# A change to a kernel

A Trainium2 kernel in raw Bass. Each change is traced through the code before it is run; then its result is given, and at the end why.

## The inputs

From the reference program:

~~~python
D_MODEL = 1024
BATCH = 1
SEQ = 128
DEPTH = 2
DEC_BATCH = 1
DEC_SEQ = 256
PAST_LEN = 128
GRID_W = 64
N_MIXERS = 2
N_HYENA_LAYERS = (DEPTH + 1) // 2
N_ATTN_LAYERS = DEPTH // 2
SHORT_CONV = 3
FILTER_HIDDEN = 64
N_BANDS = 16
POS_EMB_DIM = 1 + 2 * N_BANDS
DECAY_TARGET = 1e-2
FAST_DECAY_PCT = 0.3
SLOW_DECAY_PCT = 1.5
N_HEADS = 16
HEAD_DIM = D_MODEL // N_HEADS
WIN_ROWS = 8
WIN_COLS = 16
Q_BLOCK = 128
N_GROUPS = 4
EXPERTS_PER_GROUP = 4
N_EXPERTS = N_GROUPS * EXPERTS_PER_GROUP
TOP_K = 2
D_EXPERT = 512
DEEPNORM_ALPHA = (2 * DEPTH) ** 0.25
DEEPNORM_BETA = (8 * DEPTH) ** -0.25
LN_EPS = 1e-5
kernel_name = 'hybrid_hyena_natten_hmoe_diffusion_step'
~~~

The reference program's inputs, by name, type and shape:

~~~text
x_prompt: float32 [1, 128, 1024]
x_sample: float32 [1, 256, 1024]
cache_k: float32 [1, 1, 16, 128, 64]
cache_v: float32 [1, 1, 16, 128, 64]
c: float32 [1, 1024]
c_ctx: float32 [1024]
w_ada: float32 [2, 1024, 6144]
b_ada: float32 [2, 6144]
ln_g: float32 [2, 2, 1024]
ln_b: float32 [2, 2, 1024]
hy_w_in: float32 [1, 1024, 3072]
hy_b_in: float32 [1, 3072]
hy_conv_w: float32 [1, 3, 3072]
hy_conv_b: float32 [1, 3072]
hy_f_w1: float32 [1, 33, 64]
hy_f_b1: float32 [1, 64]
hy_f_w2: float32 [1, 64, 64]
hy_f_b2: float32 [1, 64]
hy_f_w3: float32 [1, 64, 2048]
hy_f_freq: float32 [1, 64]
hy_decay: float32 [1, 2048]
hy_d: float32 [1, 1024]
hy_w_out: float32 [1, 1024, 1024]
hy_b_out: float32 [1, 1024]
na_w_qkv: float32 [1, 1024, 3072]
na_b_qkv: float32 [1, 3072]
na_rpb: float32 [1, 16, 15, 31]
na_w_out: float32 [1, 1024, 1024]
na_b_out: float32 [1, 1024]
moe_w_group: float32 [2, 1024, 4]
moe_b_group: float32 [2, 4]
moe_w_expert: float32 [2, 1024, 16]
moe_b_expert: float32 [2, 16]
moe_w_up: float32 [2, 16, 1024, 1024]
moe_w_down: float32 [2, 16, 512, 1024]
~~~

## The kernel

This version passes the check below. Parts that the changes do not touch are left out, as marked.

~~~python
import math
from contextlib import ExitStack
import numpy as np
import concourse.bass as bass
from concourse import mybir
D = 1024
KT = D // 128
PROMPT, SAMPLE = 128, 256
TOK = PROMPT + SAMPLE
TT = TOK // 128
COND = [0, 1, 1]
DEPTH = 2
HEADS, DH = 16, 64
# ... lines 14 to 24 left out
ALPHA = (2 * DEPTH) ** 0.25
LN_EPS = 1e-5
PAD = TOK + 3
SEQ_AT = [(0, PROMPT, 1), (PROMPT, TOK, PROMPT + 2)]
# ... lines 29 to 52 stand in the diff
    return min(2 * n + 2, 2 * count - 1)
V_ADA, V_CC, V_CS, V_BQK = 0, 96, 104, 112
V_BIN, V_CW, V_CB = 128, 152, 224
DFT_COLS = 2560
# ... lines 57 to 59 left out
def shape_constants():
# ... lines 61 to 67 left out
    cp, sp = tables(PROMPT)
    dft = np.concatenate([tiles(cs), tiles(ss), tiles(cs.T / SAMPLE), tiles(ss.T / SAMPLE),
                          cp, sp, cp.T / PROMPT, sp.T / PROMPT], axis=1).astype(np.float32)
# ... lines 71 to 95 left out
def build(nc, A, y_prompt, y_sample, new_k, new_v):
# ... lines 97 to 101 left out
    with ctx:
        origin = (nc.sbuf_base + 31) // 32 * 32
        def at(name, shape, offset, dt=f32):
            return nc.alloc_sbuf_tensor_at(name, shape, dt, offset=origin + offset)
        RA = RING * 16384
        RX0 = RA + 12288 + 12384
        RTOK = RX0 + 12384
        RK = RTOK + 12288
        RM = RK + 24576
# ... lines 111 to 125 left out
        gath = at("gath", [128, 2, TT, D], RA)
# ... lines 127 to 142 left out
        rows = at("rows", [128, 3, D], RK)
# ... lines 144 to 146 left out
        dft = at("dft", [128, DFT_COLS], RM)
        tmp = at("tmp", [128, 2, 512], RM + 10240)
# ... lines 149 to 173 left out
        idx = at("idx", [128, 2, TT], RM + 4128, i32)
        pos = at("pos", [128, TT, 16], RM + 4160)
        wk = at("wk", [128, 2, TT], RM + 4352)
        xg = at("xg", [128, KT, SLOT_TOK], RM + 5888)
        sa = at("sa", [128, 4, SLOT_TOK], RM + 9984)
        he = at("he", [128, 4, SLOT_TOK], RM + 12032)
        xraw = at("xraw", [SLOT_TOK, D], RK + 12288)
        ysb = at("ysb", [SLOT_TOK, D], RK + 16384)
        arow = at("arow", [2, 2, 512], RA + 12288)
        o = RS
        x = at("x", [128, TT, D], o); o += 12288
        gate = at("gate", [128, 2, D], o); o += 8192
        ident = at("ident", [128, 128], o); o += 512
        VT = at("VT", [128, 248], o); o += 992
        mod = [at(f"mod{l}", [128, 48, 2], o + 384 * l) for l in range(2)]; o += 768
        scond = at("scond", [128, KT, 2], o); o += 64
        cols = at("cols", [128, 8], o); o += 32
        band = at("band", [128, GRID_W], o); o += 256
# ... lines 192 to 198 stand in the diff
        credit = at("credit", [128, 8], o); o += 32
        assert origin + o <= nc.sbuf_usable_end, (origin + o, nc.sbuf_usable_end)
        ps = [ctx.enter_context(nc.psum_tensor(f"bank{i}", [128, 512], f32)) for i in range(8)]
        slots = nc.dram_tensor("slots", [(MAX_BLOCKS + 2) * SLOT_TOK, D], f32).ap()
        def sem(name):
            return ctx.enter_context(nc.semaphore(name))
        w_loaded = [sem(f"w_loaded{r}") for r in range(RING)]
        expert_done = [sem(f"expert_done{l}") for l in range(DEPTH)]
        group_ready = sem("group_ready")
        evacuated = [sem(f"evacuated{b}") for b in range(8)]
        first_in, x_in, filt_in, rows_in, moe_in, att_in, dft_in = (
            sem(n) for n in ("first_in", "x_in", "filt_in", "rows_in", "moe_in", "att_in", "dft_in"))
        scond_ready, mod_ready, cond_cols = sem("scond_ready"), sem("mod_ready"), sem("cond_cols")
        marg_ready, mh_ready, decay_ready, taps_ready = (
# ... lines 213 to 219 stand in the diff
            sem(n) for n in ("s_ready", "max_ready", "p_ready", "t_ready", "pt_ready", "pv_done", "o_evac", "bm_ready"))
        kv_out = sem("kv_out")
        zero_ready, zeros_out = sem("zero_ready"), sem("zeros_out")
        all_stored = sem("all_stored")
        blocks_done = sem("blocks_done")
        y_out = sem("y_out")
        moe_sems = []
# ... lines 227 to 233 stand in the diff
        def wait_weights(eng, i):
            eng.wait_ge(w_loaded[i % RING], 16 * (i // RING + 1))
        def wait_group(eng, g):
            eng.wait_ge(group_ready, g + 1)
        def wait_evacuated(eng, g):
            eng.wait_ge(evacuated[g % 8], g // 8 + 1)
        def wait_all_evacuated(eng, end):
            for g in range(end - 8, end):
                wait_evacuated(eng, g)
# ... lines 243 to 256 stand in the diff
            def wait_slot_free(i):
                j = i - RING
                if j < 0:
                    return
                for l in range(DEPTH):
                    m = W_AT[f"moe{l}"]
                    if m <= j < m + MOE_W:
                        sp.wait_ge(expert_done[l], (j - m) // 3 + 1)
                        return
                sp.wait_ge(group_ready, last_group(j) + 1)
            def load(i, src, k):
                wait_slot_free(i)
                sp.dma_start(w_view(i, k, 4096 // k), src.rearrange("(k p) n -> p k n", p=128)
                             ).then_inc(w_loaded[i % RING], 16)
            def experts(l):
                up, down = A["moe_w_up"][l], A["moe_w_down"][l]
                first = W_AT[f"moe{l}"]
                def piece(i, src, k, n, value):
                    sp.dma_start(w_view(i, k, n), src.rearrange("o (k p) n -> p (o k) n", p=128)
                                 ).then_inc(w_loaded[i % RING], 16)
                def expert(e, i0, free):
                    for c in range(3):
                        free(c)
                        src = (up[bass.ds(e, 1), :, c * FE:(c + 1) * FE] if c < 2 else down[bass.ds(e, 1), :, :])
                        piece(i0 + c, src, 8 if c < 2 else 4, 512 if c < 2 else 1024, None)
                for e in range(2):
                    expert(e, first + 3 * e, lambda c, e=e: wait_slot_free(first + 3 * e + c))
                with sp.Fori(1, EXPERTS // 2) as p:
                    for half in range(2):
                        expert(2 * p + half, first + 3 * half,
                               lambda c, half=half: sp.wait_ge(expert_done[l], 2 * p + half - 1) if c == 0 else None)
            sp.wait_ge(first_in, 128)
            for s in range(ADA_W):
                load(W_AT["ada0"] + s, A["w_ada"][0][:, s * 512:(s + 1) * 512], 8)
            for s in range(IN_W):
# ... lines 292 to 309 stand in the diff
                return pool.dma_start(dst, bass.AP(src.tensor, src.offset, [[0, 128], [1, n]]))
            pool.dma_start(feat[:], A["k_feat"]).then_inc(filt_in, 16)
# ... lines 312 to 318 left out
            pool.dma_start(dft[:], A["k_dft"]).then_inc(dft_in, 16)
            pool.dma_start(band[:], A["k_band"]).then_inc(dft_in, 16)
            pool.dma_start(tmp[0:1, :, :].rearrange("p a n -> p (a n)"), A["hy_d"]).then_inc(dft_in, 16)
            nc.gpsimd.memset(gate[:, 0, :], 0.0).then_inc(zero_ready, 1)
            pool.wait_ge(zero_ready, 1)
            pool.wait_ge(mod_ready, 1)
            pool.dma_start(slots.rearrange("(a p) d -> p a d", p=128),
                           gate[:, 0, :].unsqueeze(1).to_broadcast([128, (MAX_BLOCKS + 2) * SLOT_TOK // 128, D])
                           ).then_inc(zeros_out, 16)
            def load_rows(l, which, bias):
                if bias is not None:
                    row_to_all(rows[:, 0, :], bias, D).then_inc(rows_in, 16)
                row_to_all(rows[:, 1, :], A["ln_g"][l, which], D).then_inc(rows_in, 16)
# ... lines 332 to 338 stand in the diff
                row_to_all(br[:, 4:20], A["moe_b_expert"][l], 16).then_inc(moe_in, 16)
                pool.dma_start(mc[:], A["k_moe"]).then_inc(moe_in, 16)
# ... lines 341 to 344 left out
                for k in range(2):
                    for t in range(TT):
                        nc.gpsimd.indirect_dma_start(
                            out=slots[:, :], out_offset=bass.IndirectOffsetOnAxis(ap=idx[:, k, t:t + 1], axis=0),
                            in_=tok[:, t, :], in_offset=None).then_inc(S["slots_filled"], 16)
# ... lines 350 to 364 stand in the diff
                pool.dma_start(rpb[i * GRID_W:(i + 1) * GRID_W, :, :],
                               bass.AP(src.tensor, first, [[1, GRID_W], [RPB_H, HEADS], [1, RPB_WIN]])).then_inc(att_in, 16)
# ... lines 367 to 373 left out
            for n in range(2 * HEADS):
# ... lines 375 to 378 left out
                nc.gpsimd.tensor_tensor(
                    bm[:, n % 4, :].rearrange("p (r c) -> p r c", c=GRID_W),
                    bass.AP(win.tensor, win.offset, [list(win.ap[0]), [-RPB_C, ROWS], [-1, GRID_W]]),
                    band[:].unsqueeze(1).to_broadcast([128, ROWS, GRID_W]), ALU.add).then_inc(bm_ready, 1)
# ... lines 383 to 387 left out
        def _(pe):
            def bank(g):
                if g >= 8:
                    wait_evacuated(pe, g - 8)
                return ps[g % 8]
            def mm(out, lhsT, rhs, first=True, last=True):
                return nc.tensor.matmul(out, lhsT, rhs, start=first, stop=last)
            def ada(l, seg):
# ... lines 396 to 402 stand in the diff
                        for k in range(KT):
                            last = mm(out[0:2, :], scond[:, k, :], w[:, k, :], k == 0, k == KT - 1)
                        last.then_inc(group_ready, 1)
                    if n >= 1:
                        out = bank(G_AT[name] + ada_col(n - 1, count))
                        wait_evacuated(pe, G_AT[name] + ada_row(n - 1))
                        for f in range(4):
                            last = nc.tensor.transpose(out[:, 2 * f:2 * f + 2],
                                                       arow[:, (first + n - 1) % 2, f * 128:(f + 1) * 128],
                                                       ident[0:2, 0:2])
                        last.then_inc(group_ready, 1)
            def gates(name, l, first_col):
                for c in range(2):
                    for h in range(2):
                        g = G_AT[name] + 2 * c + h
                        out = bank(g)
# ... lines 419 to 422 left out
            def transpose_tiles(name, src, count):
                for j in range(count):
                    out = bank(G_AT[name] + j)
# ... lines 426 to 428 left out
            def to_tokens(name, src):
                for t in range(TT):
                    for h in range(2):
                        out = bank(G_AT[name] + 2 * t + h)
# ... lines 433 to 443 left out
            mm(bank(G_AT["mlp"])[0:FH, 0:TOK], fw1[:], feat[:]).then_inc(group_ready, 1)
            pe.wait_ge(mh_ready, 1)
            mm(bank(G_AT["mlp"] + 1)[0:FH, 0:TOK], fw2[:], mh1[:]).then_inc(group_ready, 1)
# ... lines 447 to 479 left out
            for s in range(IN_W):
# ... lines 481 to 483 left out
                for f in range(4):
                    out = bank(G_AT["in"] + 4 * s + f)
# ... lines 486 to 489 left out
            to_tokens("ut", lambda j, t: uT[:, j, TILE_AT[t]:TILE_AT[t] + 128])
            wait_all_evacuated(pe, G_AT["dft"])
            spectrum("dft", tok, tok)
            pe.wait_ge(Y_ready, 6)
            for j in range(KT):
                out = bank(G_AT["inv"] + j)
                js = slice(j * 128, (j + 1) * 128)
# ... lines 497 to 501 left out
                        last = mm(out[:, 128:TOK], Y[:, 1 + q, r, js], (Ci, Si)[r][:, q, :], n == 0, n == 3)
                        n += 1
# ... lines 504 to 515 stand in the diff
            def moe(l):
                S = moe_sems[l]
# ... lines 518 to 524 stand in the diff
                out = bank(G_AT[f"logit{l}"])
                for t in range(TT):
# ... lines 527 to 529 left out
                if l == 0:
                    ada(1, 1)
                pe.wait_ge(M_ready, l + 1)
                out = bank(G_AT[f"rank{l}"])
# ... lines 534 to 539 left out
                    last = mm(out[:, 48:64], ones, Msel[:, u, :], u == 0, u == TT - 1)
                last.then_inc(group_ready, 1)
                to_tokens(f"tok{l}", lambda j, t: hT[:, j, t * 128:(t + 1) * 128])
                if l == 0:
                    ada(1, 2)
                wait_all_evacuated(pe, G_AT["ada1c"] + 6 if l == 0 else G_AT["tok1"] + 6)
                pe.wait_ge(nb_ready, l + 1)
                first = W_AT[f"moe{l}"]
                def flip_block():
                    for k in range(KT):
                        last = nc.tensor.transpose(ps[(0, 5)[k // 4]][:, (k % 4) * 128:(k % 4 + 1) * 128],
# ... lines 551 to 554 left out
                with pe.Fori(0, EXPERTS // 2) as p:
                    for half in range(2):
                        i0 = first + 3 * half
                        nb = pe.value_load(NBi[0:1, bass.ds(2 * p + half, 1)], min_val=1, max_val=MAX_NB)
                        base = pe.value_load(NBi[0:1, bass.ds(2 * p + half + 16, 1)], min_val=0, max_val=MAX_BLOCKS)
# ... lines 560 to 562 left out
                        wa, wb, wd = w_view(i0, 8, 512), w_view(i0 + 1, 8, 512), w_view(i0 + 2, 4, 1024)
# ... lines 564 to 579 left out
                                last.then_inc(S[f"y{h}_ready"], 1)
                        mm(ps[7][:, 0:2], ident[:], ident[:, 0:2]).then_inc(expert_done[l], 1)
# ... lines 582 to 590 stand in the diff
                i = W_AT["qkv"] + s
                wait_weights(pe, i)
                w = w_view(i, 8, 512)
                for f in range(4):
                    out = bank(G_AT["qk"] + 4 * s + f)
# ... lines 596 to 598 left out
            for h in range(2):
                i = W_AT["qkv"] + 4 + h
                wait_weights(pe, i)
                w = w_view(i, 8, 512)
                for t in range(TT):
                    out = bank(G_AT["v"] + TT * h + t)
# ... lines 605 to 639 left out
            def weigh(u):
# ... lines 641 to 646 left out
                hs = slice(h * DH, (h + 1) * DH)
# ... lines 648 to 663 left out
            wait_all_evacuated(pe, G_AT["out1"])
# ... lines 665 to 667 left out
        def _(act):
# ... lines 669 to 681 left out
            def ada(l, seg, from_=0, to=ADA_W + 1):
                name, first, count = ADA_SEG[l][seg]
                for n in range(from_, min(to, count + 1)):
                    if n < count:
                        g = G_AT[name] + ada_row(n)
                        wait_group(act, g)
                        nc.scalar.activation(arow[:, (first + n) % 2, :], ps[g % 8][0:2, :], ACT.Copy
                                             ).then_inc(evacuated[g % 8], 1)
                    if n >= 1:
                        g = G_AT[name] + ada_col(n - 1, count)
                        f = 4 * (first + n - 1)
                        wait_group(act, g)
                        nc.scalar.activation(mod[l][:, f:f + 4, :].rearrange("p f c -> p (f c)"), ps[g % 8][:, 0:8],
                                             ACT.Copy).then_inc(evacuated[g % 8], 1)
            ada(0, 0)
# ... lines 697 to 701 left out
            for t in range(TT):
                nc.scalar.activation(decay[:, t, :], dabs[:], ACT.Exp, scale=cols[:, t:t + 1]).then_inc(decay_ready, 1)
            act.wait_ge(taps_ready, 1)
            for n in range(12):
# ... lines 706 to 708 left out
                nc.scalar.activation(K[:, q, r, h * 512:(h + 1) * 512], ps[g % 8][:, :], ACT.Copy).then_inc(evacuated[g % 8], 1)
            def modulate_odd(name, l, shift, scale):
                for j in range(1, KT, 2):
                    g = G_AT[name] + j
                    wait_group(act, g)
                    for c, (a, b) in enumerate(((0, PROMPT), (PROMPT, TOK))):
                        last = nc.scalar.activation(hT[:, j, a:b], ps[g % 8][:, a:b], ACT.Identity,
                                                    bias=mod[l][:, shift + j, c:c + 1], scale=mod[l][:, scale + j, c:c + 1])
                    last.then_inc(evacuated[g % 8], 1)
# ... lines 718 to 720 left out
            for n in range(24):
# ... lines 722 to 725 left out
                for a, b, at_ in SEQ_AT:
                    last = nc.scalar.activation(zt[:, n % 2, at_:at_ + b - a], ps[g % 8][:, a:b], ACT.Identity,
                                                bias=VT[:, V_BIN + n:V_BIN + n + 1])
                last.then_inc(evacuated[g % 8], 1)
            act.wait_ge(z_used, 24)
            act.wait_ge(u_ready, 1)
            for n in range(6):
                g = G_AT["ut"] + n
# ... lines 734 to 749 stand in the diff
                act.wait_ge(ex_ready, l + 1)
                nc.scalar.activation(ex[:], ex[:], ACT.Exp).then_inc(ex_done, 1)
                for n in range(6):
                    g = G_AT[f"tok{l}"] + n
                    wait_group(act, g)
                    nc.scalar.activation(tok[:, n // 2, (n % 2) * 512:(n % 2 + 1) * 512], ps[g % 8][:, :], ACT.Copy
                                         ).then_inc(evacuated[g % 8], 1)
                if l == 0:
                    ada(1, 2)
                act.wait_ge(S["flip_ready"], 1)
                nc.scalar.activation(xg[:, 4:8, :].rearrange("p k s -> p (k s)"), ps[5][:, :], ACT.Copy).then_inc(S["xg_ready"], 1)
# ... lines 761 to 763 left out
                with act.Fori(0, total) as b:
# ... lines 765 to 768 left out
                    nc.scalar.activation(xg[:, 4:8, :].rearrange("p k s -> p (k s)"), ps[5][:, :], ACT.Copy).then_inc(S["xg_ready"], 1)
                    act.dma_start(xraw[:], slots[bass.ds(b * SLOT_TOK + 2 * SLOT_TOK, SLOT_TOK), :]).then_inc(S["xraw_in"], 16)
                    act.wait_ge(S["y1_ready"], b + 1)
                    act.wait_ge(S["y_stored"], b * 16 + 16)
                    nc.scalar.activation(ysb[:, 512:1024], ps[4][0:SLOT_TOK, :], ACT.Copy).then_inc(S["ysb1_ready"], 1)
                    act.wait_ge(S["ysb0_ready"], b + 1)
                    act.wait_ge(S["ysb1_ready"], b + 1)
                    act.dma_start(slots[bass.ds(b * SLOT_TOK, SLOT_TOK), :], ysb[:]).then_inc(S["y_stored"], 16)
                nc.scalar.activation(credit[:, 3:4], ident[:, 0:1], ACT.Copy).then_inc(blocks_done, 1)
# ... lines 778 to 784 stand in the diff
            for j in range(KT):
                g = G_AT["qk"] + KT + j
                wait_group(act, g)
                nc.scalar.activation(kT[:, j, :], ps[g % 8][:, 0:TOK], ACT.Identity,
                                     bias=VT[:, V_BQK + KT + j:V_BQK + KT + j + 1]).then_inc(evacuated[g % 8], 1)
# ... lines 790 to 793 left out
            for h in range(2):
                g = G_AT["kout"] + h
                wait_group(act, g)
                nc.scalar.activation(kctxT[:, 4 * h:4 * h + 4, :].rearrange("p j t -> p (j t)"), ps[g % 8][:, :], ACT.Copy
                                     ).then_inc(evacuated[g % 8], 1)
            for h in range(2):
                g = G_AT["kctx"] + h
                wait_group(act, g)
                nc.scalar.activation(kst[:, h * 512:(h + 1) * 512], ps[g % 8][:, :], ACT.Copy).then_inc(evacuated[g % 8], 1)
# ... lines 803 to 814 left out
            def flipped(u):
# ... lines 816 to 819 left out
                nc.scalar.activation(PT[:, u % 2, 0:n], ps[3 + u % 2][:, 0:n], ACT.Copy).then_inc(pt_ready, 1)
# ... lines 821 to 828 left out
        def _(dve):
            v = nc.vector
            steps = [0]
            def link(ins):
                steps[0] += 1
                ins.then_inc(dve_step, 1)
                dve.wait_ge(dve_step, steps[0])
            for g, n in ((0, 128), (1, 120)):
                wait_group(dve, g)
                last = v.tensor_copy(VT[:, 128 * g:128 * g + n], ps[g][:, 0:n])
                last.then_inc(evacuated[g], 1)
# ... lines 840 to 843 left out
            def ada(l):
                name, _, count = ADA_SEG[l][-1]
                wait_all_evacuated(dve, G_AT[name] + 2 * count)
                link(v.tensor_tensor(mod[l][:], mod[l][:], VT[:, V_ADA + 48 * l:V_ADA + 48 * l + 48].unsqueeze(2
                                     ).to_broadcast([128, 48, 2]), ALU.add))
                link(v.tensor_scalar_add(mod[l][:, 8:16, :], mod[l][:, 8:16, :], 1.0))
                v.tensor_scalar_add(mod[l][:, 32:40, :], mod[l][:, 32:40, :], 1.0).then_inc(mod_ready, 1)
                dve.wait_ge(mod_ready, l + 1)
            dve.wait_ge(filt_in, 144)
            v.scalar_tensor_tensor(out=dabs[:], in0=dabs[:], scalar=-1.0, in1=dabs[:], op0=ALU.mult, op1=ALU.max).then_inc(dabs_ready, 1)
# ... lines 854 to 859 left out
            for n in range(2):
                g = G_AT["mlp"] + n
                wait_group(dve, g)
                v.tensor_scalar(marg[:], ps[g % 8][0:FH, 0:TOK], fcol[:, n:n + 1], fcol[:, 2:3], ALU.add, ALU.mult
                                ).then_inc(evacuated[g % 8], 1)
# ... lines 865 to 870 left out
            for t in range(TT):
                dve.wait_ge(decay_ready, t + 1)
                for h in range(2):
                    hs = slice(h * 512, (h + 1) * 512)
                    g = G_AT["filt"] + 4 * t + 2 * h
                    for d in range(2):
                        wait_group(dve, g + d)
                        v.tensor_tensor(ftmp[:, d, :], ps[(g + d) % 8][:, :],
                                        decay[:, t, d * D + h * 512:d * D + (h + 1) * 512], ALU.mult
                                        ).then_inc(evacuated[(g + d) % 8], 1)
# ... lines 881 to 888 left out
            v.tensor_tensor(hsum[0:1, 1, :], hsum[0:1, 1, :], skip, ALU.add).then_inc(taps_ready, 1)
            dve.wait_ge(taps_ready, 1)
            def gates(name):
                for n in range(4):
                    g = G_AT[name] + n
                    wait_group(dve, g)
                    v.tensor_copy(gate[:, n // 2, (n % 2) * 512:(n % 2 + 1) * 512], ps[g % 8][:, :]).then_inc(evacuated[g % 8], 1)
            def modulate_even(name, l, shift, scale):
                for j in range(0, KT, 2):
# ... lines 898 to 902 left out
                    last.then_inc(evacuated[g % 8], 1)
# ... lines 904 to 909 left out
            for n in range(24):
# ... lines 911 to 914 left out
                W = PAD - 2
# ... lines 916 to 919 left out
                dst = (x0T[:, j, 1:1 + W], uT[:, j, 1:1 + W], a[:, 1:1 + W])[part]
                v.scalar_tensor_tensor(out=dst, in0=z[:, 2:2 + W], scalar=tap[2], in1=a[:, 1:1 + W],
                                       op0=ALU.mult, op1=ALU.add).then_inc(z_used, 1)
                dve.wait_ge(z_used, n + 1)
                if part == 2:
                    ins = v.tensor_tensor(uT[:, j, 1:1 + W], uT[:, j, 1:1 + W], a[:, 1:1 + W], ALU.mult)
                    if j == KT - 1:
                        ins.then_inc(u_ready, 1)
                    else:
                        link(ins)
            for n in range(6):
                q, h = divmod(n, 2)
                hs = slice(h * 512, (h + 1) * 512)
                gc = G_AT["dft"] + 2 * n
# ... lines 934 to 936 left out
                link(v.tensor_tensor(Y[:, q, 0, hs], uc[:, :], K[:, q, 0, hs], ALU.mult))
                v.tensor_tensor(Y[:, q, 1, hs], uc[:, :], K[:, q, 1, hs], ALU.mult).then_inc(evacuated[gc % 8], 1)
                link(v.tensor_tensor(tmp[:, 0, :], us[:, :], K[:, q, 1, hs], ALU.mult))
                v.tensor_tensor(tmp[:, 1, :], us[:, :], K[:, q, 0, hs], ALU.mult).then_inc(evacuated[(gc + 1) % 8], 1)
                wait_evacuated(dve, gc)
                wait_evacuated(dve, gc + 1)
                link(v.tensor_tensor(Y[:, q, 0, hs], Y[:, q, 0, hs], tmp[:, 0, :], ALU.subtract))
                v.tensor_tensor(Y[:, q, 1, hs], Y[:, q, 1, hs], tmp[:, 1, :], ALU.add).then_inc(Y_ready, 1)
                dve.wait_ge(Y_ready, n + 1)
            for j in range(KT):
                g = G_AT["inv"] + j
                wait_group(dve, g)
# ... lines 949 to 987 stand in the diff
                link(v.reduce_max(mx[:, 7, :], sc4[:], AX))
                link(v.tensor_tensor(dst, sc4[:], mx[:, 7, :].unsqueeze(2).to_broadcast([128, TT, 4]), ALU.is_equal))
            def moe(l):
# ... lines 991 to 996 left out
                v.tensor_tensor(Lg[:], ps[g % 8][:, 0:60].rearrange("p (t n) -> p t n", t=TT),
                                br[:].unsqueeze(1).to_broadcast([128, TT, 20]), ALU.add).then_inc(evacuated[g % 8], 1)
# ... lines 999 to 1003 left out
                link(v.tensor_tensor(pick, Lg[:, :, 4:20].rearrange("p t (g j) -> p t g j", g=4),
                                     ohg[:].unsqueeze(3).to_broadcast([128, TT, 4, 4]), ALU.mult))
# ... lines 1006 to 1015 left out
                v.tensor_tensor(Msel[:], M1[:], M2[:], ALU.add).then_inc(M_ready, 1)
# ... lines 1017 to 1019 left out
                v.tensor_tensor(ex[:, 12:15], mx[:, 2, :], mx[:, 1, :], ALU.subtract).then_inc(ex_ready, 1)
                g = G_AT[f"rank{l}"]
                wait_group(dve, g)
                v.tensor_copy(R[:], ps[g % 8][:, 0:64]).then_inc(evacuated[g % 8], 1)
# ... lines 1024 to 1042 left out
                v.tensor_copy(idx[:], idxf[:]).then_inc(idx_ready, 1)
                dve.wait_ge(ex_done, l + 1)
                link(v.tensor_reduce(mx[:, 3, :], ex[:, 0:12].rearrange("p (t g) -> p t g", t=TT), AX, ALU.add))
                link(v.tensor_scalar_add(mx[:, 4, :], ex[:, 12:15], 1.0))
                link(v.tensor_tensor(mx[:, 3, :], mx[:, 3, :], mx[:, 4, :], ALU.mult))
                link(v.reciprocal(wk[:, 0, :], mx[:, 3, :]))
                link(v.tensor_tensor(wk[:, 1, :], wk[:, 0, :], ex[:, 12:15], ALU.mult))
                v.memset(credit[:, 2:3], 0.0).then_inc(S["y_stored"], 16)
# ... lines 1051 to 1055 left out
                with dve.Fori(0, total) as b:
                    dve.wait_ge(S["b_ready"], b + 1)
                    dve.wait_ge(S["sa_ready"], b + 1)
                    v.tensor_tensor(he[:].rearrange("p f s -> p (f s)"), sa[:].rearrange("p f s -> p (f s)"),
                                    ps[2][:, 0:4 * SLOT_TOK], ALU.mult).then_inc(S["he_ready"], 1)
                    flipped(b + 2)
                    dve.wait_ge(S["y0_ready"], b + 1)
# ... lines 1063 to 1086 stand in the diff
                g = G_AT["qk"] + j
                wait_group(dve, g)
                v.tensor_scalar(qT[:, j, :], ps[g % 8][:, 0:TOK], VT[:, V_BQK + j:V_BQK + j + 1], DH ** -0.5,
                                ALU.add, ALU.mult).then_inc(evacuated[g % 8], 1)
            dve.wait_ge(att_in, 80)
            for n in range(6):
                g = G_AT["v"] + n
                h, t = divmod(n, TT)
                hs = slice(h * 512, (h + 1) * 512)
                wait_group(dve, g)
                v.tensor_tensor(tok[:, t, hs], ps[g % 8][:, :], bv[:, hs], ALU.add).then_inc(evacuated[g % 8], 1)
# ... lines 1098 to 1108 left out
            def heads_out(o):
                dve.wait_ge(p_ready, 8 * o + 8)
                link(v.reciprocal(rden[:, 8 * o:8 * o + 8], den[:, 8 * o:8 * o + 8]))
                dve.wait_ge(pv_done, 8 * o + 8)
                t, h = divmod(o, 2)
                v.tensor_tensor(otok[:, t, h * 512:(h + 1) * 512].rearrange("p (h d) -> p h d", d=DH),
                                ps[5 + o % 3][:, :].rearrange("p (h d) -> p h d", d=DH),
                                rden[:, 8 * o:8 * o + 8].unsqueeze(2).to_broadcast([128, 8, DH]), ALU.mult
# ... lines 1117 to 1122 left out
            for j in range(KT):
                g = G_AT["ot"] + j
# ... lines 1125 to 1131 stand in the diff
        "hy_f_freq", "hy_decay", "hy_d", "hy_w_out", "hy_b_out",
        "na_w_qkv", "na_b_qkv", "na_rpb", "na_w_out", "na_b_out",
        "moe_w_group", "moe_b_group", "moe_w_expert", "moe_b_expert", "moe_w_up", "moe_w_down"]
_OUTS = [("y_prompt", (1, PROMPT, D)), ("y_sample", (1, SAMPLE, D)),
         ("new_k", (1, 1, HEADS, PROMPT, DH)), ("new_v", (1, 1, HEADS, PROMPT, DH))]
def kernel(**inputs):
# ... lines 1138 to 1148 left out
    return tuple(r.results[0][f"out_{n}"] for n, _ in _OUTS)
~~~

## The check

Each version is built for the chip and then run in the instruction-level simulator with its race detector on. The run must end, and the outputs must be finite and agree with the reference within bounds. A version can fail by a data race, a semaphore race, a deadlock, NaN or inf, wrong values, a read of memory that it has not written, or a refusal by the build. The simulator fills memory that was never written with NaN and refuses most reads of bytes that still belong to an earlier tile. The race detector takes semaphore waits and drains, with what follows from them, as order. Queue order serves between TensorE's matmuls and transposes, except in the row-tile case below; on another engine it does not order a compute instruction's write after an earlier compute instruction's read, whatever the distance. It also counts as data races, when nothing orders them, two engines on one PSUM bank and 32-partition quadrant, reads included; two matmuls from different row tiles of one tiling mode into one bank and quadrant; and two Pool instructions in which different Q7 cores both read or both write the same 16 partitions, the cores being counted from each operand's start partition. A wait on an engine's compute instruction covers its earlier compute instructions. Most reads of SBUF or PSUM bytes last written under another tensor's name are refused, padding included.

## Change 1, to the kernel above

~~~diff
--- before.py
+++ after.py
@@ -29,24 +29,27 @@
 TILE_AT = [1, PROMPT + 2, PROMPT + 2 + 128]
 NEG = -1.0e30
 RING = 6
+ADA_EARLY = 6
 ADA_W, IN_W, OUT_W, QKV_W = 12, 6, 2, 6
 MOE_W = 3 * EXPERTS
 W_AT, W_N = {}, {}
 _at = 0
-for _name, _n in [("ada0", ADA_W), ("in", IN_W), ("out0", OUT_W), ("ada1", ADA_W), ("moe0", MOE_W),
-                  ("qkv", QKV_W), ("out1", OUT_W), ("moe1", MOE_W)]:
+for _name, _n in [("ada0", ADA_W), ("in", IN_W), ("out0", OUT_W), ("ada1", ADA_EARLY), ("moe0", MOE_W),
+                  ("ada1late", ADA_W - ADA_EARLY), ("qkv", QKV_W), ("out1", OUT_W), ("moe1", MOE_W)]:
     W_AT[_name], W_N[_name] = _at, _n
     _at += _n
 G_AT = {}
 _at = 0
 for _name, _n in [("vec", 2), ("ada0", 24), ("mlp", 2), ("filt", 12), ("filtK", 12), ("gm0", 4), ("xm0", 8),
-                  ("in", 24), ("ut", 6), ("dft", 12), ("inv", 8), ("out0", 6), ("ada1a", 12), ("gf0", 4), ("xf0", 8),
-                  ("logit0", 1), ("ada1b", 6), ("rank0", 1), ("tok0", 6), ("ada1c", 6),
+                  ("in", 24), ("ut", 6), ("dft", 12), ("inv", 8), ("out0", 6), ("ada1a", 4), ("gf0", 4), ("xf0", 8),
+                  ("logit0", 1), ("ada1b", 4), ("rank0", 1), ("tok0", 6), ("ada1c", 4), ("ada1d", 12),
                   ("gm1", 4), ("xm1", 8), ("qk", 16), ("v", 6), ("kout", 2), ("kctx", 2),
                   ("ot", 8), ("out1", 6), ("gf1", 4), ("xf1", 8), ("logit1", 1), ("rank1", 1), ("tok1", 6)]:
     G_AT[_name] = _at
     _at += _n
-ADA_SEG = {0: [("ada0", 0, 12)], 1: [("ada1a", 0, 6), ("ada1b", 6, 3), ("ada1c", 9, 3)]}
+ADA_SEG = {0: [("ada0", 0, 12)], 1: [("ada1a", 0, 2), ("ada1b", 2, 2), ("ada1c", 4, 2), ("ada1d", ADA_EARLY, 6)]}
+def ada_piece(l, n):
+    return W_AT["ada1late"] + n - ADA_EARLY if l == 1 and n >= ADA_EARLY else W_AT[f"ada{l}"] + n
 def ada_row(n):
     return 0 if n == 0 else 2 * n - 1
 def ada_col(n, count):
@@ -192,7 +195,7 @@
         fcol = at("fcol", [FH, 4], o); o += 32
         st = at("st", [128, TT, 2, 6], o); o += 160
         mv = at("mv", [128, TT, 2], o); o += 32
-        sd = at("sd", [128, 2, TT], o); o += 32
+        sd = at("sd", [128, 3, TT], o); o += 64
         nmax = at("nmax", [128, 48], o); o += 192
         den = at("den", [128, 48], o); o += 192
         rden = at("rden", [128, 48], o); o += 192
@@ -213,7 +216,8 @@
             sem(n) for n in ("marg_ready", "mh_ready", "decay_ready", "taps_ready"))
         dabs_ready, guards_ready, z_ready, z_used, u_ready, Y_ready = (
             sem(n) for n in ("dabs_ready", "guards_ready", "z_ready", "z_used", "u_ready", "Y_ready"))
-        var_ready, sd_ready, ln_done, dve_step = sem("var_ready"), sem("sd_ready"), sem("ln_done"), sem("dve_step")
+        var_ready, sd_ready, mean_ready, norm_done, ln_done, dve_step, first_scaled = (
+            sem(n) for n in ("var_ready", "sd_ready", "mean_ready", "norm_done", "ln_done", "dve_step", "first_scaled"))
         ex_ready, ex_done, M_ready, nb_ready, idx_ready = (
             sem(n) for n in ("ex_ready", "ex_done", "M_ready", "nb_ready", "idx_ready"))
         s_ready, max_ready, p_ready, t_ready, pt_ready, pv_done, o_evac, bm_ready = (
@@ -227,7 +231,7 @@
         for l in range(DEPTH):
             moe_sems.append({n: sem(f"{n}{l}") for n in (
                 "slots_filled", "xraw0_in", "xraw_in", "flip_ready", "xg_ready", "a_ready", "sa_ready", "b_ready", "he_ready",
-                "y0_ready", "y1_ready", "ysb0_ready", "ysb1_ready", "y_stored", "rows_back")})
+                "y0_ready", "y1_ready", "ysb0_ready", "ysb1_ready", "y_stored", "rows_back0_", "rows_back1_", "rows_back2_")})
         block = ctx.enter_context(nc.Block())
         def w_view(i, k, n):
             return ring[i % RING][:, :].rearrange("p (k n) -> p k n", k=k)
@@ -243,14 +247,16 @@
         @block.sync
         def _(sp):
             def last_group(j):
-                for name, group, groups in (("ada0", "ada0", 1), ("in", "in", 4), ("out0", "out0", TT),
-                                            ("ada1", "ada1", 1), ("qkv", "qk", 4), ("out1", "out1", TT)):
+                for l in range(DEPTH):
+                    for seg, first, count in ADA_SEG[l]:
+                        for n in range(count):
+                            if ada_piece(l, first + n) == j:
+                                return G_AT[seg] + ada_row(n)
+                    if 0 <= j - W_AT[f"out{l}"] < OUT_W:
+                        return G_AT[f"out{l}"] + OUT_W * (TT - 1) + j - W_AT[f"out{l}"]
+                for name, group, groups in (("in", "in", 4), ("qkv", "qk", 4)):
                     s = j - W_AT[name]
                     if 0 <= s < W_N[name]:
-                        if name[:3] == "ada":
-                            for seg, at0, count in ADA_SEG[int(name[3])]:
-                                if at0 <= s < at0 + count:
-                                    return G_AT[seg] + ada_row(s - at0)
                         if name == "qkv" and s >= 4:
                             return G_AT["v"] + TT * (s - 4) + TT - 1
                         return G_AT[group] + groups * s + groups - 1
@@ -292,18 +298,21 @@
                 load(W_AT["in"] + s, A["hy_w_in"][0][:, s * 512:(s + 1) * 512], 8)
             for s in range(OUT_W):
                 load(W_AT["out0"] + s, A["hy_w_out"][0][:, s * 512:(s + 1) * 512], 8)
-            for s in range(ADA_W):
-                load(W_AT["ada1"] + s, A["w_ada"][1][:, s * 512:(s + 1) * 512], 8)
+            for s in range(ADA_EARLY):
+                load(ada_piece(1, s), A["w_ada"][1][:, s * 512:(s + 1) * 512], 8)
             experts(0)
+            for s in range(ADA_EARLY, ADA_W):
+                load(ada_piece(1, s), A["w_ada"][1][:, s * 512:(s + 1) * 512], 8)
             for s in range(QKV_W):
                 load(W_AT["qkv"] + s, A["na_w_qkv"][0][:, s * 512:(s + 1) * 512], 8)
             for s in range(OUT_W):
                 load(W_AT["out1"] + s, A["na_w_out"][0][:, s * 512:(s + 1) * 512], 8)
             experts(1)
-            sp.wait_ge(ln_done, 4)
-            sp.dma_start(y_prompt[0], x[:, 0, :]).then_inc(y_out, 16)
-            sp.dma_start(y_sample[0].rearrange("(t p) d -> p t d", p=128), x[:, 1:3, :]).then_inc(y_out, 16)
-            sp.wait_ge(y_out, 32)
+            for t in range(TT):
+                sp.wait_ge(ln_done, 3 * TT + t + 1)
+                dst = y_prompt[0] if t == 0 else y_sample[0, (t - 1) * 128:t * 128, :]
+                sp.dma_start(dst, x[:, t, :]).then_inc(y_out, 16)
+            sp.wait_ge(y_out, 48)
         @block.gpsimd
         def _(pool):
             def row_to_all(dst, src, n):
@@ -332,7 +341,7 @@
                 row_to_all(rows[:, 2, :], A["ln_b"][l, which], D).then_inc(rows_in, 16)
             def moe_side(l):
                 S = moe_sems[l]
-                pool.wait_ge(ln_done, 2 * l + 1)
+                pool.wait_ge(ln_done, TT * (2 * l + 1))
                 pool.dma_start(wr[:, :, 0:4], A["moe_w_group"][l].rearrange("(k p) n -> p k n", p=128)).then_inc(moe_in, 16)
                 pool.dma_start(wr[:, :, 4:20], A["moe_w_expert"][l].rearrange("(k p) n -> p k n", p=128)).then_inc(moe_in, 16)
                 row_to_all(br[:, 0:4], A["moe_b_group"][l], 4).then_inc(moe_in, 16)
@@ -350,15 +359,15 @@
                 pool.wait_ge(S["slots_filled"], 96)
                 pool.dma_start(xraw[:], slots[0:SLOT_TOK, :]).then_inc(S["xraw0_in"], 16)
                 pool.wait_ge(all_stored, l + 1)
-                for k in range(2):
-                    for t in range(TT):
+                for t in range(TT):
+                    for k in range(2):
                         nc.gpsimd.indirect_dma_start(
                             out=gath[:, k, t, :], out_offset=None, in_=slots[:, :],
-                            in_offset=bass.IndirectOffsetOnAxis(ap=idx[:, k, t:t + 1], axis=0)).then_inc(S["rows_back"], 16)
+                            in_offset=bass.IndirectOffsetOnAxis(ap=idx[:, k, t:t + 1], axis=0)).then_inc(S[f"rows_back{t}_"], 16)
             pool.wait_ge(Y_ready, 6)
             load_rows(0, 0, A["hy_b_out"])
             moe_side(0)
-            pool.wait_ge(ln_done, 2)
+            pool.wait_ge(ln_done, TT * 2)
             for i in range(2):
                 src = A["na_rpb_rev"]
                 first = RPB_H - (WIN_ROWS - 3) * RPB_C - WIN_COLS - (RPB_WIN - 1) + i * RPB_C
@@ -396,7 +405,7 @@
                 name, first, count = ADA_SEG[l][seg]
                 for n in range(count + 1):
                     if n < count:
-                        i = W_AT[f"ada{l}"] + first + n
+                        i = ada_piece(l, first + n)
                         out = bank(G_AT[name] + ada_row(n))
                         wait_weights(pe, i)
                         w = w_view(i, 8, 512)
@@ -504,12 +513,12 @@
                 last.then_inc(group_ready, 1)
             wait_all_evacuated(pe, G_AT["out0"])
             def project_out(l, src):
-                for h in range(2):
-                    i = W_AT[f"out{l}"] + h
-                    wait_weights(pe, i)
-                    w = w_view(i, 8, 512)
-                    for t in range(TT):
-                        out = bank(G_AT[f"out{l}"] + TT * h + t)
+                for t in range(TT):
+                    for h in range(OUT_W):
+                        i = W_AT[f"out{l}"] + h
+                        wait_weights(pe, i)
+                        w = w_view(i, 8, 512)
+                        out = bank(G_AT[f"out{l}"] + OUT_W * t + h)
                         for k in range(KT):
                             last = mm(out[:, :], src[:, k, t * 128:(t + 1) * 128], w[:, k, :], k == 0, k == KT - 1)
                         last.then_inc(group_ready, 1)
@@ -518,7 +527,7 @@
                 if l == 0:
                     ada(1, 0)
                 gates(f"gf{l}", l, 40)
-                pe.wait_ge(ln_done, 2 * l + 1)
+                pe.wait_ge(ln_done, TT * (2 * l + 1))
                 transpose_tiles(f"xf{l}", x, KT)
                 wait_all_evacuated(pe, G_AT[f"logit{l}"])
                 pe.wait_ge(moe_in, 80 * (l + 1))
@@ -582,9 +591,10 @@
                 pe.wait_ge(blocks_done, 2 * l + 2)
             project_out(0, yT)
             moe(0)
+            ada(1, 3)
             pe.wait_ge(mod_ready, 2)
             gates("gm1", 1, 16)
-            pe.wait_ge(ln_done, 2)
+            pe.wait_ge(ln_done, TT * 2)
             transpose_tiles("xm1", x, KT)
             wait_all_evacuated(pe, G_AT["qk"])
             for s in range(4):
@@ -734,16 +744,18 @@
                 wait_group(act, g)
                 nc.scalar.activation(tok[:, n // 2, (n % 2) * 512:(n % 2 + 1) * 512], ps[g % 8][:, :], ACT.Copy
                                      ).then_inc(evacuated[g % 8], 1)
-            def root(n):
-                act.wait_ge(var_ready, n + 1)
-                nc.scalar.activation(sd[:, 0, :], sd[:, 1, :], ACT.Sqrt).then_inc(sd_ready, 1)
+            def normalize(n, t):
+                act.wait_ge(var_ready, TT * n + t + 1)
+                nc.scalar.activation(sd[:, 0, t:t + 1], sd[:, 1, t:t + 1], ACT.Sqrt).then_inc(sd_ready, 1)
+                act.wait_ge(mean_ready, TT * n + t + 1)
+                nc.scalar.activation(x[:, t, :], x[:, t, :], ACT.Identity, bias=sd[:, 2, t:t + 1], scale=sd[:, 0, t:t + 1]
+                                     ).then_inc(norm_done, 1)
             def moe(l):
                 S = moe_sems[l]
+                for t in range(TT):
+                    normalize(2 * l, t)
                 if l == 0:
-                    ada(1, 0, 0, 3)
-                root(2 * l)
-                if l == 0:
-                    ada(1, 0, 3)
+                    ada(1, 0)
                 modulate_odd(f"xf{l}", l, 24, 32)
                 if l == 0:
                     ada(1, 1)
@@ -778,7 +790,20 @@
                 act.wait_ge(S["y_stored"], total * 16 + 16)
                 act.wait_ge(S["xraw_in"], total * 16 + 16)
                 nc.scalar.activation(credit[:, 1:2], ident[:, 0:1], ACT.Copy).then_inc(all_stored, 1)
-                root(2 * l + 1)
+                def scale_first(t):
+                    act.wait_ge(S[f"rows_back{t}_"], 32)
+                    nc.scalar.activation(gath[:, 0, t, :], gath[:, 0, t, :], ACT.Copy, scale=wk[:, 0, t:t + 1]
+                                         ).then_inc(first_scaled, 1)
+                if l == 0:
+                    ada(1, 3, 0, 3)
+                scale_first(0)
+                scale_first(1)
+                normalize(2 * l + 1, 0)
+                scale_first(2)
+                normalize(2 * l + 1, 1)
+                normalize(2 * l + 1, 2)
+                if l == 0:
+                    ada(1, 3, 3)
             moe(0)
             act.wait_ge(mod_ready, 2)
             modulate_odd("xm1", 1, 0, 8)
@@ -949,39 +974,45 @@
                 for a, b, at_ in SEQ_AT:
                     last = v.tensor_tensor(yT[:, j, a:b], ps[g % 8][:, a:b], x0T[:, j, at_:at_ + b - a], ALU.mult)
                 last.then_inc(evacuated[g % 8], 1)
-            def layer_norm(n):
+            def statistics(t):
+                for h in range(2):
+                    link(v.bn_stats(st[:, t, h, :], x[:, t, h * 512:(h + 1) * 512]))
+                link(v.bn_aggr(mv[:, t, :], st[:, t, :, :].rearrange("p a b -> p (a b)")))
+                v.tensor_scalar_add(sd[:, 1, t:t + 1], mv[:, t, 1:2], LN_EPS).then_inc(var_ready, 1)
+            def center(n, t):
+                dve.wait_ge(sd_ready, TT * n + t + 1)
+                link(v.reciprocal(sd[:, 0, t:t + 1], sd[:, 0, t:t + 1]))
+                v.tensor_scalar(sd[:, 2, t:t + 1], mv[:, t, 0:1], sd[:, 0, t:t + 1], -1.0, ALU.mult, ALU.mult
+                                ).then_inc(mean_ready, 1)
+            def affine(n, t):
+                dve.wait_ge(norm_done, TT * n + t + 1)
+                link(v.tensor_tensor(x[:, t, :], x[:, t, :], rows[:, 1, :], ALU.mult))
+                v.tensor_tensor(x[:, t, :], x[:, t, :], rows[:, 2, :], ALU.add).then_inc(ln_done, 1)
+            def sum_and_norm(n, add_to_x):
                 for t in range(TT):
-                    for h in range(2):
-                        link(v.bn_stats(st[:, t, h, :], x[:, t, h * 512:(h + 1) * 512]))
-                    link(v.bn_aggr(mv[:, t, :], st[:, t, :, :].rearrange("p a b -> p (a b)")))
-                v.tensor_scalar_add(sd[:, 1, :], mv[:, :, 1], LN_EPS).then_inc(var_ready, 1)
-                dve.wait_ge(sd_ready, n + 1)
-                link(v.reciprocal(sd[:, 0, :], sd[:, 0, :]))
-                for t in range(TT):
-                    link(v.tensor_scalar(x[:, t, :], x[:, t, :], mv[:, t, 0:1], sd[:, 0, t:t + 1], ALU.subtract, ALU.mult))
-                for t in range(TT):
-                    link(v.tensor_tensor(x[:, t, :], x[:, t, :], rows[:, 1, :], ALU.mult))
-                for t in range(TT):
-                    ins = v.tensor_tensor(x[:, t, :], x[:, t, :], rows[:, 2, :], ALU.add)
-                    if t < TT - 1:
-                        link(ins)
-                ins.then_inc(ln_done, 1)
-                dve.wait_ge(ln_done, n + 1)
+                    add_to_x(t)
+                    statistics(t)
+                    if t > 0:
+                        affine(n, t - 1)
+                    center(n, t)
+                affine(n, TT - 1)
+                dve.wait_ge(ln_done, TT * (n + 1))
             def residual(l):
                 dve.wait_ge(rows_in, 80 * l + 48)
                 if l == 0:
                     dve.wait_ge(x_in, 32)
-                for n in range(6):
-                    g = G_AT[f"out{l}"] + n
-                    h, t = divmod(n, TT)
-                    hs = slice(h * 512, (h + 1) * 512)
-                    wait_group(dve, g)
-                    buf = tmp[:, n % 2, :]
-                    v.tensor_tensor(buf, ps[g % 8][:, :], rows[:, 0, hs], ALU.add).then_inc(evacuated[g % 8], 1)
-                    wait_evacuated(dve, g)
-                    link(v.tensor_tensor(buf, buf, gate[:, COND[t], hs], ALU.mult))
-                    link(v.scalar_tensor_tensor(out=x[:, t, hs], in0=x[:, t, hs], scalar=ALPHA, in1=buf,
-                                                op0=ALU.mult, op1=ALU.add))
+                def add_projection(t):
+                    for h in range(OUT_W):
+                        g = G_AT[f"out{l}"] + OUT_W * t + h
+                        hs = slice(h * 512, (h + 1) * 512)
+                        wait_group(dve, g)
+                        buf = tmp[:, h, :]
+                        v.tensor_tensor(buf, ps[g % 8][:, :], rows[:, 0, hs], ALU.add).then_inc(evacuated[g % 8], 1)
+                        wait_evacuated(dve, g)
+                        link(v.tensor_tensor(buf, buf, gate[:, COND[t], hs], ALU.mult))
+                        link(v.scalar_tensor_tensor(out=x[:, t, hs], in0=x[:, t, hs], scalar=ALPHA, in1=buf,
+                                                    op0=ALU.mult, op1=ALU.add))
+                sum_and_norm(2 * l, add_projection)
             def first_of(dst, src, top):
                 link(v.tensor_tensor(sc4[:], src, top.unsqueeze(2).to_broadcast([128, TT, 4]), ALU.is_equal))
                 link(v.tensor_tensor(sc4[:], sc4[:], mc[:, MC_PREF:MC_PREF + 4].unsqueeze(1).to_broadcast([128, TT, 4]), ALU.mult))
@@ -1063,24 +1094,19 @@
                     dve.wait_ge(S["y_stored"], b * 16 + 16)
                     v.tensor_copy(ysb[:, 0:512], ps[3][0:SLOT_TOK, :]).then_inc(S["ysb0_ready"], 1)
                 v.memset(credit[:, 5:6], 0.0).then_inc(blocks_done, 1)
-                if l == 0:
-                    ada(1)
-                dve.wait_ge(S["rows_back"], 96)
-                for t in range(TT):
-                    link(v.tensor_scalar(gath[:, 0, t, :], gath[:, 0, t, :], wk[:, 0, t:t + 1], None, ALU.mult))
-                for t in range(TT):
+                dve.wait_ge(rows_in, 80 * (l + 1))
+                def add_experts(t):
+                    dve.wait_ge(first_scaled, TT * l + t + 1)
+                    dve.wait_ge(S[f"rows_back{t}_"], 32)
                     link(v.scalar_tensor_tensor(out=gath[:, 0, t, :], in0=gath[:, 1, t, :], scalar=wk[:, 1, t:t + 1],
                                                 in1=gath[:, 0, t, :], op0=ALU.mult, op1=ALU.add))
-                for t in range(TT):
                     link(v.tensor_tensor(gath[:, 0, t, :], gath[:, 0, t, :], gate[:, COND[t], :], ALU.mult))
-                for t in range(TT):
                     link(v.scalar_tensor_tensor(out=x[:, t, :], in0=x[:, t, :], scalar=ALPHA, in1=gath[:, 0, t, :],
                                                 op0=ALU.mult, op1=ALU.add))
-                dve.wait_ge(rows_in, 80 * (l + 1))
-                layer_norm(2 * l + 1)
+                sum_and_norm(2 * l + 1, add_experts)
             residual(0)
-            layer_norm(0)
             moe(0)
+            ada(1)
             gates("gm1")
             modulate_even("xm1", 1, 0, 8)
             for j in range(KT):
@@ -1125,7 +1151,6 @@
                 wait_group(dve, g)
                 v.tensor_copy(oT[:, j, :], ps[g % 8][:, 0:TOK]).then_inc(evacuated[g % 8], 1)
             residual(1)
-            layer_norm(2)
             moe(1)
 _INS = ["x_prompt", "x_sample", "cache_k", "cache_v", "c", "c_ctx", "w_ada", "b_ada", "ln_g", "ln_b",
         "hy_w_in", "hy_b_in", "hy_conv_w", "hy_conv_b", "hy_f_w1", "hy_f_b1", "hy_f_w2", "hy_f_b2", "hy_f_w3",
~~~

### Trace

1. The hunks in order.
- Tables: `ADA_EARLY = 6`. `ada1` shrinks to 6 weight pieces, and `ada1late` with 6 follows `moe0`. Groups become `ada1a` 4, `ada1b` 4, `ada1c` 4 and a new `ada1d` 12. `ADA_SEG` and `ada_piece` are touched.
- `sd` grows from two to three columns of TT, and the offset by 32 bytes.
- New semaphores are `mean_ready`, `norm_done`, `first_scaled`; `rows_back` becomes three per layer.
- `last_group` uses `ada_piece`, and out groups are ordered tile first.
- Sync: late ada loads follow `experts(0)`; outputs are stored per tile.
- Pool: `ln_done` thresholds are scaled by TT; gathers run tile first, each tile on its own semaphore.
- PE: `ada_piece`, the `project_out` loop swap, the `ln_done` thresholds, and `ada(1, 3)` after `moe(0)`.
- Act: `root` becomes `normalize`; `scale_first` is added; `ada(1, 3)` is split around the second normalization.
- DVE: `layer_norm` becomes `statistics`, `center`, `affine`; `ada(1)` moves after `moe(0)`.

2. Weight indices. ada0 0..11, in 12..17, out0 18..19, ada1 20..25, moe0 26..73, ada1late 74..79, qkv 80..85, out1 86..87, moe1 from 88 (EXPERTS is 16 by the reference). moe0 starts at 26, and 26 mod 6 = 2; it was 32 before, also 2. The ring slots of the expert loop are unchanged. Does sync free the right slot? For piece 20, j = 14, found under "in": group 64 + 4·2 + 3 = 75, which is right. For piece 24, j = 18 gives `G_AT["out0"]` + 2·2 + 0, the last tile's use of half 0, matching the new PE order. For moe piece 31, j = 25 is ada1 n = 5, so `ada1c` row 1. For late piece 74, j = 68 is inside moe0 and waits for `expert_done[0]` at (68 − 26)//3 + 1 = 15. These indices agree.

3. Group numbers: vec 0, ada0 2, mlp 26, filt 28, filtK 40, gm0 52, xm0 56, in 64, ut 88, dft 94, inv 106, out0 114, ada1a 120..123, gf0 124..127, xf0 128..135, logit0 136, ada1b 137..140, rank0 141, tok0 142..147, ada1c 148..151, ada1d 152..163, gm1 164. The three-piece segments became two-piece ones of 4 groups, so the old `ada1c` of 6 groups ended at 163 and the new one ends at 151.

4. The first normalization, tile 0. DVE links the residual into `x`, then runs `bn_stats`, `bn_aggr`, and writes `sd[:, 1, 0:1]` with `var_ready` = 1. Act waits for 1 and writes `sd[:, 0, 0:1]`, `sd_ready` = 1. DVE waits for 1, takes the reciprocal through `link`, writes `sd[:, 2, 0:1]`, `mean_ready` = 1. Act waits, rewrites `x[:, 0, :]`, `norm_done` = 1. In the next trip DVE works on `x[:, 1, :]`, then `affine(0, 0)` waits for `norm_done` 1. Can `mv` be overwritten early in the next use? Its readers precede `var_ready` or `mean_ready`, which Act awaits before the `norm_done` that DVE awaits. That closes it. The last tile gives `ln_done` = 3, which PE and Pool await through `TT * (2 * l + 1)` = 3.

5. Operands. Act takes `[128, 1]` SBUF columns for bias and scale, which the Trainium skill's ScalarE page permits as per-partition pointers. `v.tensor_scalar` with one pointer scalar and an immediate is also a Vector scalar form. The new `sd` column is written by `center` before Act reads it. The growth of 32 bytes is small and the total cannot be formed.

6. Does the earlier ada work run through? PE calls `ada(1, 0)` after out0, using 120..123; its second trip waits for Act's evacuation of 120. Act is first in `normalize(0, t)`, t = 0..2, which needs DVE, which needs only out0 groups 114..119, already issued by PE. Act then reaches `ada(1, 0)`. After that come gf0, xf0, logit0, `ada(1, 1)`, rank0, tok0 and `ada(1, 2)` at 148..151 on PE, and Act's share of them in the same order. No circle here in the printed lines.

7. The line after `ada(1, 2)` on PE is not in any hunk: `wait_all_evacuated(pe, G_AT["ada1c"] + 6 if l == 0 else G_AT["tok1"] + 6)`. Is its constant still the end of `ada1c`? For l = 0 it is 148 + 6 = 154, where 152 is the end. The helper loops over `range(end - 8, end)`, thus g = 146..153. The last two waits are `wait_evacuated(pe, 152)`, that is `evacuated[0] >= 152 // 8 + 1` = 20, and `evacuated[1] >= 20` for 153.

8. What can supply the twentieth increment of `evacuated[0]`? One increment is made per group, on bank g % 8. Groups 0, 8, ..., 144 give 19. Group 152 is the first row of `ada1d`; its matmuls are issued by `ada(1, 3)`, which stands on PE after `moe(0)`. Its evacuation is Act's `ada(1, 3, 0, 3)`, after Act's whole expert loop and `all_stored`. The printed increments in the expert loop go to `moe_sems`, `expert_done`, `blocks_done` and the like, not to `evacuated`; the flip, a copy of `ps[5]`, increments `S["xg_ready"]`. So the count stays 19.

9. PE therefore stops inside `moe(0)`, before the first `flip_block`, in wait of something that only PE's own later instructions start. Act waits at `S["flip_ready"]`, DVE for expert work, and Pool at `all_stored`. Sync waits for `expert_done[0]` of the first experts. No other engine can raise bank 0's count. In the old numbering 158 + 6 = 164 was exactly the end of `ada1c`, so the same line held.

10. The remaining places. `rows_back{t}_` gets two gathers of 16 and is awaited at the total of 32. `first_scaled` reaches 3 per layer, awaited at `TT * l + t + 1`. `y_out` totals 48 over three stores. DVE's `ada(1)` waits through `G_AT["ada1d"]` + 2·6 = 164, which is right. `gate` for the second sum is rewritten by `gates("gm1")` only after `moe(0)` on the same engine and behind `ln_done`. These come after the stop in any case.

11. Weighing. No race shows before the stop in the printed lines. The stale `+ 6` makes PE wait for groups 152 and 153, which are now produced after that wait. It does not depend on timing, so the forecast is a hang in the first expert layer.

Verdict before the run: it deadlocks (chance of passing: 3 in 100).

### Result

The version deadlocked.

~~~text
DeadlockException: Deadlock detected!
simulate(): machine quiescent with 7 timeline(s) still parked — deadlock:
  Core 0: PE waits for ACT, ACT waits for PE.
  The program has branches, so an instruction said to be still to come may never run.
  Core 0: PE is stuck at I-1527 (EventSemaphore, just before kernel.py:559): evacuated0 (Sem109) is 19 and must be >= 20. ACT I-3576 (Activation, kernel.py:698) would add 1, but comes 25 instructions after I-3517, where ACT is stuck; 10 more instructions would add to it.
  Core 0: ACT is stuck at I-3517 (Activation, kernel.py:772): flip_ready0 (Sem166) is 0 and must be >= 1. PE I-1536 (Matmult, kernel.py:559) would add 1, but comes 9 instructions after I-1527, where PE is stuck; 2 more instructions would add to it.
  Core 0: PL is stuck at I-411 (RegisterMove, just before kernel.py:364): all_stored (Sem160) is 0 and must be >= 1. ACT I-3574 (Activation, kernel.py:792) would add 1, but comes 24 instructions after I-3517, where ACT is stuck; 1 more instruction would add to it.
  Core 0: DVE is stuck at I-4705 (TensorCopy, kernel.py:1085): flip_ready0 (Sem166) is 0 and must be >= 1. PE I-1536 (Matmult, kernel.py:559) would add 1, but comes 9 instructions after I-1527, where PE is stuck; 2 more instructions would add to it.
  Core 0: SP is stuck at I-5423 (FusedRegOps, just before kernel.py:281): expert_done0 (Sem106) is 0 and must be >= 1. PE I-1680 (Matmult, kernel.py:403) would add 1, but comes 110 instructions after I-1527, where PE is stuck; 1 more instruction would add to it.
~~~

## Trying a fix

Steps 7 to 9 found this fault: evacuated0 at 19 against 20 is the wait for group 152, from the stale `+ 6`. Since `ada1c` has 4 groups, the repair ends the wait at 152. The late `arow` writes, which overlap `gath`, move ahead of `all_stored`.

~~~diff
--- before.py
+++ after.py
@@ -552,5 +552,5 @@
                 if l == 0:
                     ada(1, 2)
-                wait_all_evacuated(pe, G_AT["ada1c"] + 6 if l == 0 else G_AT["tok1"] + 6)
+                wait_all_evacuated(pe, G_AT["ada1c"] + 4 if l == 0 else G_AT["tok1"] + 6)
                 pe.wait_ge(nb_ready, l + 1)
                 first = W_AT[f"moe{l}"]
@@ -788,4 +788,6 @@
                     act.dma_start(slots[bass.ds(b * SLOT_TOK, SLOT_TOK), :], ysb[:]).then_inc(S["y_stored"], 16)
                 nc.scalar.activation(credit[:, 3:4], ident[:, 0:1], ACT.Copy).then_inc(blocks_done, 1)
+                if l == 0:
+                    ada(1, 3)
                 act.wait_ge(S["y_stored"], total * 16 + 16)
                 act.wait_ge(S["xraw_in"], total * 16 + 16)
@@ -795,6 +797,4 @@
                     nc.scalar.activation(gath[:, 0, t, :], gath[:, 0, t, :], ACT.Copy, scale=wk[:, 0, t:t + 1]
                                          ).then_inc(first_scaled, 1)
-                if l == 0:
-                    ada(1, 3, 0, 3)
                 scale_first(0)
                 scale_first(1)
@@ -803,6 +803,4 @@
                 normalize(2 * l + 1, 1)
                 normalize(2 * l + 1, 2)
-                if l == 0:
-                    ada(1, 3, 3)
             moe(0)
             act.wait_ge(mod_ready, 2)
~~~

Groups 144 to 151 are evacuated before the first flip, so PE proceeds. `arow` and `gath[:, 1, 0, :]` both start at RA + 12288; with `ada(1, 3)` finished before `all_stored`, the gathers follow every use of `arow`. PE reaches that work after `blocks_done` 2, which Act has already raised, so no new circle forms. Left-out lines, the `sd` growth and later code that never ran remain risks, but passing is likelier than not. Chance of passing: 80 in 100.

The patched version passed the check.

The run confirms that the repaired wait ends and that the whole version passes; it was not run on a chip. The patch cures the fault. The sentence before the run on `blocks_done` is inexact: Act raises it by one, and DVE's `v.memset(credit[:, 5:6], 0.0).then_inc(blocks_done, 1)` supplies the second count, without waiting for `ada(1, 3)`. The patch gives up the overlap of the late `ada(1, 3)` with the gathers and the second normalization, while the late weight pieces stay behind `experts(0)`. Moving `ada(1, 3)` ahead of `all_stored` was not tested alone; giving `arow` bytes of its own might be another mend for that overlap, if SBUF has room for them.

## Why change 1 failed

The rule that decides the case comes from the code: a wait on a count that only instructions behind it on the same queue can lead to is never met. Before the change `ada1c` was 158 to 163, so `+ 6` reached its exact end, and that protected the line. A chip would hang too: the Trainium skill's page on debugging hangs lists unsatisfiable semaphore waits as a cause (not run on a chip).

The trace in hindsight. The forecast before the first run was right. Steps 7 and 8 decided it, and the message bears them out.

Step 6 is false at "needs only out0 groups 114..119": `residual(0)` also waits for `rows_in` at 48 and `x_in` at 32.

Step 10 missed an overlap behind the stop. `gath[:, 1, 0, :]` occupies 4096 bytes from `RA + 12288`, exactly where `arow` lies. Act's `ada(1, 3, 0, 3)` uses `arow` just after raising `all_stored`, which frees Pool's gathers, and nothing printed orders the two. That is likely a race; the patched version removes it, and no run showed it.

To carry over. When a table of group counts is resized, recompute every literal offset added to a table entry, also on lines outside the diff, and check that each group waited for is issued before the wait. When a step moves later, check whose buffer shares its bytes at the new time.
